# A change to a kernel

A Trainium2 kernel in raw Bass. Each change is traced through the code before it is run; then its result is given, and at the end why.

## The inputs

From the reference program:

~~~python
D_MODEL = 2048
BATCH = 1
SEQ = 256
DEPTH = 1
MEM_LEN = 256
A_HEADS = 6
A_HEAD_DIM = 128
A_KV_RANK = 256
IDX_HEADS = 16
IDX_DIM = 64
TOPK_MAX = 256
Q_BLOCK = 128
B_HEADS = 12
B_KV_HEADS = 2
B_HEAD_DIM = 64
WINDOW = 128
BAND_BLOCK = 128
C_HEADS = 4
C_HEAD_DIM = 128
NUM_BUCKETS = 32
MAX_DISTANCE = 128
EPS = 1e-6
A_WIDTH = A_HEADS * A_HEAD_DIM
B_WIDTH = B_HEADS * B_HEAD_DIM
B_KV_WIDTH = B_KV_HEADS * B_HEAD_DIM
C_WIDTH = C_HEADS * C_HEAD_DIM
N_BRANCH = 3
IN_SIZES = (A_WIDTH, A_KV_RANK, IDX_HEADS * IDX_DIM, IDX_DIM, IDX_HEADS, A_WIDTH,
            B_WIDTH, B_KV_WIDTH, B_KV_WIDTH, B_WIDTH,
            C_WIDTH, C_WIDTH,
            N_BRANCH * D_MODEL)
IN_COLS = sum(IN_SIZES)
N_META = 16
POOL_WIDTH = D_MODEL // 2
POOL_WINDOWS = (2, 4, 8, 16)
N_POOL_GROUPS = len(POOL_WINDOWS)
POOL_GROUP_DIM = POOL_WIDTH // N_POOL_GROUPS
CONV_WIDTH = D_MODEL // 2
CONV_KERNEL = 31
D_FF = 4 * D_MODEL
IN_COLS_2 = POOL_WIDTH + 2 * CONV_WIDTH + 2 * D_MODEL
def setup_inputs(seed=0):
    out = dict(first_inputs(seed))
    for name, value in second_inputs(seed + 1).items():
        if name != "x":
            out[name + "_2"] = value
    return out
def setup_inputs(seed=0):
    import zlib
    import numpy as np
    out = dict(_drawn_inputs(seed))
    spreads = {}
    factors = {'norm_g': 2.907,
     'kv_norm_g': 8.0,
     'idx_k_ln_g': 4.277,
     'idx_k_ln_b': 7.786,
     'q_norm_a': 8.0,
     'k_norm_a': 8.0,
     'q_norm_b': 8.0,
     'k_norm_b': 8.0,
     'sinks_b': 200.0,
     'mem_norm_g': 8.0,
     'q_norm_c': 8.0,
     'k_norm_c': 8.0,
     'gate_bias': 8.0,
     'b_dw_2': 200.0,
     'conv_ln_b_2': 200.0,
     'meta_2': 6.211,
     'g_pre_mix_2': 8.0,
     'pool_scale_2': 8.0,
     'conv_ln_g_2': 64.0,
     'g_post_mix_2': 8.0,
     'g_pre_mlp_2': 8.0,
     'g_post_mlp_2': 8.0}
    for name, (base, spread) in spreads.items():
        noise = np.random.default_rng([zlib.crc32(name.encode()), seed]).standard_normal(out[name].shape)
        drawn = base * np.exp(spread * noise) if base else spread * noise
        out[name] = __import__('jax').numpy.asarray(drawn.astype(out[name].dtype))
    for name, factor in factors.items():
        out[name] = (out[name] * factor).astype(out[name].dtype)
    return out
~~~

## The kernel

This version passes the check below. Parts that the changes do not touch are left out, as marked.

~~~python
import math
from contextlib import ExitStack
import numpy as np
import concourse.bass as bass
from concourse import mybir
F32 = mybir.dt.float32
F32R = mybir.dt.float32r
ALU = mybir.AluOpType
ACT = mybir.ActivationFunctionType
AX = mybir.AxisListType.X
P = 128
D = 2048
KT = D // P
T = 256
META = 16
TM = T + META
A_HEADS, B_HEADS, C_HEADS = 6, 12, 4
IDX_HEADS, IDX_DIM, B_DIM = 16, 64, 64
TOPK = min(256, T // 4)
WINDOW = 128
BUCKETS, MAX_DISTANCE = 32, 128
# ... lines 22 to 26 left out
EPS, LN_EPS = 1e-6, 1e-5
# ... lines 28 to 36 left out
E_AQ, E_CKV, E_IQ = 0, 6, 8
L_AGATE, L_BQ, L_BK, L_BV, L_BGATE, L_CQ, L_CGATE = 0, 6, 12, 13, 14, 20, 24
ROWS0 = [("gate_bias", 48), ("norm_g", 16), ("mem_norm_g", 16), ("g_pre_mix_2", 16), ("g_post_mix_2", 16), ("g_pre_mlp_2", 16)]
ROWS1 = [("g_post_mlp_2", 16), ("pool_scale_2", 8), ("b_dw_2", 8), ("conv_ln_g_2", 8), ("conv_ln_b_2", 8), ("kv_norm_g", 2),
         ("q_norm_a", 1), ("k_norm_a", 1), ("q_norm_c", 1), ("k_norm_c", 1)]
HALF_ROWS = ["q_norm_b", "k_norm_b", "idx_k_ln_g", "idx_k_ln_b"]
DW_ROWS = TAPS * (CONV_W // P)
# ... lines 44 to 47 left out
N0 = sum(n for _, n in ROWS0)
N1 = sum(n for _, n in ROWS1) + len(HALF_ROWS)
PARAM_GROUPS = [(0, N0), (N0, N1), (N0 + N1, DW_ROWS // 2), (N0 + N1 + DW_ROWS // 2, DW_ROWS // 2)]
PARAMS = _at
DVE_TILES = 6
POOL_ORDER = (3, 2, 1, 0)
# ... lines 54 to 69 left out
def repeat(eng, count, unroll, body, chain=None, links=0):
# ... lines 71 to 87 left out
        self.w, self.col0, self.slabs, self.rhs, self.wide, self.cols, self.stride, self.row0 = w, col0, slabs, rhs, wide, cols, stride, row0
# ... lines 89 to 91 left out
        self.steps, self.parts, self.unroll = steps, parts, unroll
# ... lines 93 to 104 left out
def build(nc, A, out):
    ctx = ExitStack()
    with ctx:
        ctx.enter_context(nc.sbuf_tensor("arena", [P, 53200], F32))
        BASE = 16512
        def at(name, kb, shape, dt=F32):
            return nc.alloc_sbuf_tensor_at(name, shape, dt, offset=BASE + int(kb * KB))
        def sem(name):
            return ctx.enter_context(nc.semaphore(name))
# ... lines 114 to 116 left out
        params = at("params", 64, [P, PARAMS])
        ident = at("ident", 66, [P, P])
        ones = at("ones", 66.5, [P, P])
        blocks = at("blocks", 67, [P, P])
        center = at("center", 67.5, [IDX_DIM, P])
        square = at("square", 68, [P, 2, 2 * TM])
        sumsq = at("sumsq", 72.25, [P, 2, TM])
        rstd = at("rstd", 74.5, [P, 2 * T])
        tmp = at("tmp", 76.5, [P, 2, 2 * TM])
        gate = at("gate", 80.75, [P, 2, 2 * TM])
        Z = 85
        hT = at("hT", Z, [P, KT, 2, T], F32R)
        late = at("late", Z + 32, [P, 28, T])
        mem_pair = at("mem_pair", Z + 32, [P, KT, 2, T], F32R)
        mkv = at("mkv", Z + 114, [P, 8, T])
        mem_in = at("mem_in", Z + 64, [P, 2, D])
        x_in = at("x_in", Z + 80, [P, 2, D])
        turned = at("turned", Z + 96, [P, KT, T])
# ... lines 135 to 152 left out
        small = at("small", 65.71875, [P, 72])
# ... lines 154 to 157 left out
        h1 = at("h1", Z, [P, KT, TM])
        uT = at("uT", Z + 17, [P, KT, 2, TM], F32R)
# ... lines 160 to 168 left out
        gate_b = at("gate_b", Z + 102.25, [P, KT, T])
        m_pair = at("m_pair", Z + 17, [P, KT, 2, T], F32R)
        mixed = at("mixed", Z + 52, [P, KT, T])
        u2 = at("u2", Z + 17, [P, KT, 2, T], F32R)
# ... lines 173 to 178 stand in the diff
        relT = at("relT", Z + 2.5, [A_HEADS + B_HEADS, BUCKETS])
        brow = at("brow", Z + 3, [A_HEADS + B_HEADS, 2 * T])
        zrow = at("zrow", Z + 5, [A_HEADS + B_HEADS, 2 * T])
        acc = ctx.enter_context(nc.psum_tensor("acc", [P, 4, 512], F32))
        aux = ctx.enter_context(nc.psum_tensor("aux", [P, 4, 512], F32))
        spill_x = nc.dram_tensor("spill_x", [P, KT, T], F32, kind="Internal").ap()
        NB = A_HEADS + B_HEADS
        bias_dram = nc.dram_tensor("bias_rows", [NB, 2 * T], F32, kind="Internal")
        iw = small[:, 0:32].rearrange("p (t h) -> p t h", t=2)
        negmax = small[:, 32:36].rearrange("p (b t) -> p b t", b=2)
        denom = small[:, 36:40].rearrange("p (b t) -> p b t", b=2)
# ... lines 190 to 195 stand in the diff
        S = {}
        def s(name):
            if name not in S:
                S[name] = sem(name)
            return S[name]
        starts = bucket_starts()
        A = {n: (v[0] if v.shape[0] == 1 else v) for n, v in A.items()}
        def column(name, k=0):
            return params[:, COL[name] + k:COL[name] + k + 1]
        def tiles_of(src, first, n):
            return src[:, first:first + n, :].rearrange("p a t -> p (a t)")
        def norm(src, first, n, mat, inv, group, gain, both=False):
            return (tiles_of(src, first, n), n * T, mat, inv, both, group, COL[gain])
        HEAD_NORMS = [(ikn[:], T, blocks, 1.0 / IDX_DIM, False, ("ikw", 0), COL["idx_k_ln_g"])]
# ... lines 210 to 220 left out
        INDEX_AT = {"early": {21: 0, 22: 2, 25: 4, 26: 6, 29: 8, 30: 10}, "late": {0: 12, 1: 14}}
# ... lines 222 to 224 left out
        HEADS = [("A", h) for h in range(A_HEADS)] + [("C", h) for h in range(C_HEADS)] + [("B", h) for h in range(B_HEADS)]
        HEAD_AT = {"late": {12 + 4 * h: h for h in range(6)},
                   "w_up_a": {4 * h: 6 + h for h in range(11)},
                   "w_up_c": {6 + 4 * h: 17 + h for h in range(5)}}
        META_AT = 8
# ... lines 230 to 236 stand in the diff
            return (0, P) if t == 0 else (P, 3 * P)
        def logits_of(n):
            a, b = (lg, ptb) if HEADS[n][0] == "A" else (lg_bc, ptb_bc)
            width = 4 * P if HEADS[n][0] == "C" else 3 * P
# ... lines 241 to 247 left out
        jobs = {}
# ... lines 249 to 255 left out
        for w, b, slabs, before in (("w_up_a", 0, [3, 3], 0), ("w_up_c", 2, [2, 2], 3), ("w_up_b", 1, [3, 3], 5)):
# ... lines 257 to 276 left out
        for name, job in order:
# ... lines 278 to 305 left out
        def stream(eng, split, name, body=None, chain=None, links=0, beside=None):
# ... lines 307 to 328 left out
        def multiply(pe, job, i, u, beside=None):
            for idx, (p, part, k0, kt, last) in enumerate(job.pieces):
# ... lines 331 to 339 left out
                for j in range(p.cols // P):
                    bk = acc[:, 2 * bank + j, :]
                    for k in range(kt):
# ... lines 343 to 354 left out
                        else:
                            pe.matmul(bk[:, 0:T], low, a, start=False, stop=False, skip_group_check=True)
                            mm = pe.matmul(bk, high, both, start=False, stop=final, skip_group_check=True)
# ... lines 358 to 360 left out
        def group_done(eng, job, i, u, part=0):
            g, bank, last = job.group(i, u, part)
            eng.wait_ge(used, PAIRS + last + 1)
            return acc[:, 2 * bank:2 * bank + 2, :], g
        def folded(name, group):
            return 2 + jobs[name].group0 + group + 1
        def fold(dve, dst, banks):
            return dve.tensor_reduce(dst, banks.rearrange("p j (h t) -> p j t h", h=2), AX, ALU.add)
        block = ctx.enter_context(nc.Block())
        @block.sync
        def _(sp):
# ... lines 372 to 382 stand in the diff
                    sp.dma_start(prow[at_row:at_row + 1, 1, half * 64:half * 64 + 64], A[name].rearrange("(a n) -> a n", a=1)).then_inc(s("params_in"), 16)
                at_row += 1
            taps = A["w_dw_2"].rearrange("t (c n) -> (t c) n", n=P)
            for half in range(2):
# ... lines 387 to 401 stand in the diff
            link = Chain(pool, pool_link)
            link(pool.memset(ones[:], 1.0))
            link(pool.memset(ident[:], 0.0))
            link(pool.affine_select(out=ident[:], in_=ident[:], compare_op=ALU.not_equal, fill=1.0, base=0,
# ... lines 406 to 410 left out
            pool.sem_inc(s("consts"), 1)
            def gather_squares(count, first, width=2 * T, done=0):
                view = sumsq.rearrange("p a t -> p (a t)")[:, 0:width]
                for r in range(count):
                    q = first + r
                    pool.wait_ge(s("squared"), q + 1)
                    if r == 0:
                        pool.tensor_copy(view, square[:, q % 2, 0:width]).then_inc(s("gathered"), 1)
# ... lines 419 to 434 stand in the diff
            pool.dma_start(toep[:], bass.AP(bias_dram, 0, [[1, P], [2 * T, NB], [1, T]])).then_inc(s("toep_in"), 16)
            pool.wait_ge(s("flip_copied"), NB // 2)
            pool.affine_select(out=toep[:], in_=toep[:], compare_op=ALU.is_ge, fill=NEG, base=P,
                               pattern=[[0, NB], [-1, T]], channel_multiplier=1).then_inc(s("toep_masked"), 1)
# ... lines 439 to 469 left out
                def body(i, u):
                    n = steps0 + i
                    pool.wait_ge(s("sig_ready"), n + 1)
                    pool.wait_ge(s("up_ready"), n + 1)
                    d2 = dst[:, bass.ds(i * 2, 2), :].rearrange("p a t -> p (a t)")
                    if add:
                        link(pool.tensor_tensor(gate[:, 1, 0:2 * T], gate[:, 0, 0:2 * T], tmp[:, 1, 0:2 * T], ALU.mult))
                        pool.tensor_tensor(d2, d2, gate[:, 1, 0:2 * T], ALU.add).then_inc(s("merged_step"), 1)
                    else:
                        pool.tensor_tensor(d2, gate[:, 0, 0:2 * T], tmp[:, 1, 0:2 * T], ALU.mult).then_inc(s("merged_step"), 1)
                    if beside:
                        beside(i)
# ... lines 482 to 495 left out
            def add_square(q, parity, first=False):
                pool.wait_ge(s("squared"), q + 1)
                sq = square[:, parity, 0:2 * T].rearrange("p (a t) -> p a t", a=2)
                if first:
                    pool.tensor_copy(sumsq[:, :, META:TM], sq).then_inc(s("gathered"), 1)
                else:
                    pool.wait_ge(s("gathered"), q)
                    pool.tensor_tensor(sumsq[:, :, META:TM], sumsq[:, :, META:TM], sq, ALU.add).then_inc(s("gathered"), 1)
# ... lines 504 to 536 left out
            for q, g in enumerate(POOL_ORDER):
# ... lines 538 to 550 left out
                pool.sem_inc(s("d_ready"), 1)
            conv_taps(8 * TAPS)
            merge("pool_out", m, 24, False)
            for g in range(8):
                pool.wait_ge(s("up_ready"), 32 + g + 1)
                pool.wait_ge(s("gate_b_sig"), g + 1)
                v = tmp[:, g % 2, 0:2 * T]
                link(pool.tensor_tensor(v, v, gate_b[:, 2 * g:2 * g + 2, :].rearrange("p a t -> p (a t)"), ALU.mult))
                d2 = m[:, 2 * g:2 * g + 2, :].rearrange("p a t -> p (a t)")
# ... lines 560 to 565 stand in the diff
            def add_down(q):
                job = jobs[f"w_down{q}"]
                def body(i, u):
                    g = i * job.unroll + u
# ... lines 570 to 617 stand in the diff
                if q is not None:
                    src, width, _, _, _, (job, group), _ = HEAD_NORMS[q]
                    if q == 0:
                        act.wait_ge(s("ik_copied"), 1)
                    act.wait_ge(acc_free, folded(job, group))
                    if q >= 1:
                        act.wait_ge(s("head_stats"), q)
                    act.activation(square[:, 0, 0:width], src, ACT.Square).then_inc(s("head_squared"), 1)
# ... lines 626 to 708 left out
            def square_of(v, parity, q):
                act.wait_ge(s("gathered"), q - 1)
                act.activation(square[:, parity, 0:2 * T].rearrange("p (a t) -> p a t", a=2), v, ACT.Square).then_inc(s("squared"), 1)
# ... lines 712 to 758 left out
            def m_high(g):
                act.wait_ge(s("merged_step"), 32 + g + 1)
                act.activation(m_pair[:, 2 * g:2 * g + 2, 0, :], m[:, 2 * g:2 * g + 2, :], ACT.Copy).then_inc(s("m_high"), 1)
# ... lines 762 to 769 left out
            def sq_mixed(i, u, part):
                g = 2 * i + u
                act.wait_ge(s("mixed"), g + 1)
# ... lines 773 to 794 stand in the diff
                job = jobs[name]
                if beside:
                    for step in range(job.steps):
                        multiply(pe, job, step // job.unroll, step % job.unroll, beside)
                    return
                repeat(pe, job.steps, job.unroll, lambda i, u: multiply(pe, job, i, u))
            def stat(width, gathered):
                pe.wait_ge(s("gathered"), gathered)
                v = sumsq.rearrange("p a t -> p (a t)")
                for a in range(2):
                    mm = pe.matmul(aux[:, 0, 0:width], ones[:], v[:, a * width:(a + 1) * width], start=(a == 0), stop=(a == 1))
                mm.then_inc(s("stats"), 1)
            def stat_wide(width, gathered, lo):
                pe.wait_ge(s("gathered"), gathered)
                for a in range(2):
                    mm = pe.matmul(aux[:, 0, 0:width], ones[:], sumsq[:, a, lo:TM], start=(a == 0), stop=(a == 1))
# ... lines 811 to 838 stand in the diff
                if q is None:
                    return
                _, width, mat, _, both, _, _ = HEAD_NORMS[q]
# ... lines 842 to 844 left out
                if both:
                    for a in range(2):
                        mm = pe.matmul(aux[:, 1, 0:T], mat[:], square[:, 0, a * T:(a + 1) * T], start=(a == 0), stop=(a == 1))
                else:
                    mm = pe.matmul(aux[:, 1, 0:width], mat[:], square[:, 0, 0:width], start=True, stop=True)
                mm.then_inc(s("head_stats"), 1)
            def index_steps(name, n):
                first = stages(INDEX_AT[name], n, 0)
# ... lines 853 to 981 left out
            def layer_norm_sums(n):
                if n == LN_SLAB:
                    pe.wait_ge(s("conv_done"), 1)
                    pe.wait_ge(s("pool_taps"), (8 - DVE_TILES) * TAPS)
                    for k in range(8):
                        mm = pe.matmul(aux[:, 1, 0:T], ones[:], conv[:, k, :], start=(k == 0), stop=(k == 7))
                    mm.then_inc(s("conv_sum"), 1)
                r = n - LN_SLAB - 3
                if 0 <= r < 4:
                    pe.wait_ge(s("conv_sq"), r + 1)
                    for a in range(2):
                        mm = pe.matmul(aux[:, 0, 0:T], ones[:], square[:, r % 2, a * T:(a + 1) * T], start=(r == 0 and a == 0), stop=(r == 3 and a == 1))
                    mm.then_inc(s("conv_squares"), 1)
            products("pool_out", layer_norm_sums)
# ... lines 996 to 1073 stand in the diff
                job = jobs[name]
                def body(i, u, part):
                    banks, _ = group_done(dve, job, i, u)
                    g = i * job.unroll + u
                    ins = fold(dve, dst[:, bass.ds(tile0 + g * 2, 2), :], banks)
                    ins.then_inc(acc_free, 1)
# ... lines 1080 to 1086 stand in the diff
            splitting("ikw", ikw_body)
            def norm_steps(name, n):
                q = stages(NORM_AT[name], n, 1)
                if q is not None:
                    _, width, _, inv, both, _, _ = HEAD_NORMS[q]
# ... lines 1092 to 1095 left out
                    dve.tensor_scalar(rstd[:, 0:w], aux[:, 1, 0:w], inv, EPS, ALU.mult, ALU.add).then_inc(s("head_var"), 1)
# ... lines 1097 to 1099 left out
                src, width, _, _, both, _, gain = HEAD_NORMS[q]
# ... lines 1101 to 1273 left out
            def wo_body(i, u, part):
# ... lines 1275 to 1278 left out
                dve.wait_ge(s("folded"), g + 1)
                dve.sem_inc(acc_free, 1)
            def meta_step(n):
# ... lines 1282 to 1285 left out
                sqm = gate[:, 0, 0:KT * META]
                link(dve.tensor_tensor(sqm.rearrange("p (k t) -> p k t", k=KT), h1[:, :, 0:META], h1[:, :, 0:META], ALU.mult))
                link(dve.memset(sumsq[:, 1, 0:META], 0.0))
                dve.tensor_reduce(sumsq[:, 0, 0:META], sqm.rearrange("p (k t) -> p t k", k=KT), AX, ALU.add).then_inc(s("meta_sums"), 1)
# ... lines 1290 to 1296 stand in the diff
                g = 2 * i + u
                link(dve.tensor_copy(glu[:, 2 * g:2 * g + 2, TAPS - 1 - META:], banks[:, :, 0:TM]))
                dve.sem_inc(s("values_moved"), 1)
                dve.sem_inc(acc_free, 1)
            def gates_body(i, u, part):
                dve.wait_ge(s("glu_sig"), 2 * i + u + 1)
                dve.sem_inc(acc_free, 1)
            def pools_body(i, u, part):
                banks, _ = group_done(dve, jobs["pools"], i, u)
# ... lines 1306 to 1410 left out
            def mixed_body(i, u, part):
                banks, _ = group_done(dve, jobs["w_o_2"], i, u)
                g = 2 * i + u
                fold(dve, mixed[:, bass.ds(2 * g, 2), :], banks).then_inc(s("mixed"), 1)
                dve.wait_ge(s("mixed"), g + 1)
# ... lines 1416 to 1428 stand in the diff
                    banks, _ = group_done(dve, job, i, u)
                    g = i * job.unroll + u
                    v = tmp[:, u, 0:2 * T].rearrange("p (a t) -> p a t", a=2)
                    link(fold(dve, v, banks))
                    dve.sem_inc(acc_free, 1)
                    f = tmp[:, u, 0:2 * T]
                    link(dve.scalar_tensor_tensor(out=f, in0=f, scalar=0.0, in1=f, op0=ALU.max, op1=ALU.mult))
                    hi, lo = f_pair[:, bass.ds(g * 2, 2), 0, :], f_pair[:, bass.ds(g * 2, 2), 1, :]
                    link(dve.tensor_copy(hi, v))
                    dve.tensor_tensor(lo, v, hi.bitcast(F32), ALU.subtract).then_inc(s("f_ready"), 1)
                return body
            def down_body(q):
                job = jobs[f"w_down{q}"]
                def body(i, u, part):
                    banks, _ = group_done(dve, job, i, u)
                    g = i * job.unroll + u
                    dve.wait_ge(s("down_added"), 8 * q + g)
                    fold(dve, tmp[:, u, 0:2 * T].rearrange("p (a t) -> p a t", a=2), banks).then_inc(s("down"), 1)
                    dve.wait_ge(s("down"), 8 * q + g + 1)
                    dve.sem_inc(acc_free, 1)
                return body
            for q in range(4):
# ... lines 1451 to 1461 stand in the diff
          "w_pool_out_2", "w_dw_2", "b_dw_2", "conv_ln_g_2", "conv_ln_b_2", "w_conv_out_2", "w_o_2", "g_post_mix_2",
          "g_pre_mlp_2", "w_up_2", "w_down_2", "g_post_mlp_2"]
def kernel(**inputs):
# ... lines 1465 to 1475 left out
~~~

## The check

Each version is built for the chip and then run in the instruction-level simulator with its race detector on. The run must end, and the outputs must be finite and agree with the reference within bounds. A version can fail by a data race, a semaphore race, a deadlock, NaN or inf, wrong values, a read of memory that it has not written, or a refusal by the build. The simulator fills memory that was never written with NaN and refuses most reads of bytes that still belong to an earlier tile.

## Change 1, to the kernel above

~~~diff
--- before.py
+++ after.py
@@ -173,6 +173,7 @@
         f_pair = at("f_pair", Z + 84, [P, KT, 2, T], F32R)
         y = at("y", Z + 52, [P, KT, T])
         rows_out = at("rows_out", Z + 68, [P, 2, D])
+        rows_h = at("rows_h", Z + 17, [P, 2, D])
         prow = at("prow", Z, [P, 4, P])
         meta_in = at("meta_in", Z + 17, [META, D])
         relb = at("relb", Z + 2, [BUCKETS, A_HEADS + B_HEADS])
@@ -190,6 +191,7 @@
         top8 = small[:, 40:56].rearrange("p (t e) -> p t e", t=2)
         sinks = small[:, 56:68]
         esink = small[:, 68:72].rearrange("p (b t) -> p b t", b=2)
+        inv_ms, out_ms, out_scale = small[:, 0:2], small[:, 2:4], small[:, 4:6]
         landed = [sem(f"landed{s}") for s in range(STAGES)]
         issued, high_done, split_done, used, acc_free = sem("issued"), sem("high_done"), sem("split_done"), sem("used"), sem("acc_free")
         act_link, dve_link, pool_link = sem("act_link"), sem("dve_link"), sem("pool_link")
@@ -230,7 +232,9 @@
         SILU_AT = 48
         def stages(table, n, lag):
             return table.get(n - lag)
-        WIDTHS = [T, T, TM, T, T, T, T]
+        RSTD = [rstd[:, T:2 * T], rstd[:, 0:T], rstd[:, 0:TM], rstd[:, 0:T], rstd[:, 0:T]]
+        X_AT = 0
+        X_NORM_AT = 9
         def head_cols(kind, t):
             if kind == "C":
                 return t * T, (t + 1) * T
@@ -372,11 +376,10 @@
             def rows(name):
                 v = A[name]
                 return v.rearrange("(a n) -> a n", n=P)
-            at_row = 0
             for group, members in enumerate((ROWS0, ROWS1)):
                 at_row = 0
                 for name, n in members:
-                    sp.dma_start(prow[at_row:at_row + n, group, :], rows(name)).then_inc(s("params_in"), 16)
+                    sp.dma_start(prow[at_row:at_row + n, group, :], rows(name)).then_inc(s("params0_in") if group == 0 else s("params_in"), 16)
                     at_row += n
             for name in HALF_ROWS:
                 for half in range(2):
@@ -387,15 +390,13 @@
                 sp.dma_start(prow[0:DW_ROWS // 2, 2 + half, :], taps[half * DW_ROWS // 2:(half + 1) * DW_ROWS // 2, :]).then_inc(s("params_in"), 16)
             sp.dma_start(relb[:], A["rel_bias"]).then_inc(s("params_in"), 16)
             sp.dma_start(sinks, A["sinks_b"].partition_broadcast(P)).then_inc(s("sinks_in"), 16)
-            sp.dma_start(mem_in[:], A["mem"].rearrange("(t p) d -> p t d", p=P)).then_inc(s("mem_in"), 16)
-            sp.dma_start(x_in[:], A["x"].rearrange("(t p) d -> p t d", p=P)).then_inc(s("x_in"), 16)
             for name in names:
                 job = jobs[name]
                 repeat(sp, job.steps, job.unroll, lambda i, u: [load_slab(sp, job, i, u, idx) for idx in range(job.S)])
-            for r in range(4):
-                sp.wait_ge(s("rows_ready"), 2 * r + 2)
-                for t in range(2):
-                    sp.dma_start(out[0, t * P:(t + 1) * P, r * 512:(r + 1) * 512], rows_out[:, t, r * 512:(r + 1) * 512]).then_inc(s("stored"), 16)
+            for e in range(8):
+                r, t = e // 2, e % 2
+                sp.wait_ge(s("rows_ready"), e + 1)
+                sp.dma_start(out[0, t * P:(t + 1) * P, r * 512:(r + 1) * 512], rows_out[:, t, r * 512:(r + 1) * 512]).then_inc(s("stored"), 16)
             sp.wait_ge(s("stored"), 16 * 8)
         @block.gpsimd
         def _(pool):
@@ -419,16 +420,16 @@
                     else:
                         pool.wait_ge(s("gathered"), q)
                         pool.tensor_tensor(view, view, square[:, q % 2, 0:width], ALU.add).then_inc(s("gathered"), 1)
+            gather_squares(8, 0)
             pool.wait_ge(s("bias_rows"), 1)
             pool.dma_start(bias_dram.ap(), brow[:]).then_inc(s("bias_out"), 16)
-            gather_squares(8, 0)
             pool.wait_ge(s("stats"), 1)
             gather_squares(8, 8)
             pool.wait_ge(s("turned_pe"), 16)
             link(pool.memset(flip[:], 0.0))
             pool.affine_select(out=flip[:], in_=flip[:], compare_op=ALU.not_equal, fill=1.0, base=1 - P,
                                pattern=[[1, P]], channel_multiplier=1).then_inc(s("flip_made"), 1)
-            pool.wait_ge(s("turned_done"), 16)
+            pool.wait_ge(s("turned_done"), 8)
             pool.dma_start(spill_x, turned[:]).then_inc(s("x_out"), 16)
             pool.wait_ge(s("bias_out"), 16)
             pool.wait_ge(used, PAIRS + jobs["ikw"].slab0)
@@ -560,6 +561,10 @@
                 pool.tensor_tensor(d2, d2, v, ALU.add).then_inc(s("merged_step"), 1)
             for g in range(8):
                 add_square(24 + g, g % 2, g == 0)
+            for r in range(8):
+                pool.wait_ge(s("h2_part"), r + 1)
+                v = h1[:, 2 * r:2 * r + 2, META:TM]
+                pool.tensor_tensor(v, v, gate[:, r % 2, 0:2 * T].rearrange("p (a t) -> p a t", a=2), ALU.add).then_inc(s("h2"), 1)
             pool.wait_ge(s("stats"), 4)
             for g in range(8):
                 add_square(32 + g, g % 2, g == 0)
@@ -570,48 +575,68 @@
                     pool.wait_ge(s("down"), q * 8 + g + 1)
                     d2 = y[:, bass.ds(g * 2, 2), :].rearrange("p a t -> p (a t)")
                     pool.tensor_tensor(d2, d2, tmp[:, u, 0:2 * T], ALU.add).then_inc(s("down_added"), 1)
-                repeat(pool, job.steps, job.unroll, body)
-            pool.wait_ge(s("h2"), 16)
+                    if q == 3 and g >= 1:
+                        add_square(40 + g - 1, (g - 1) % 2, g == 1)
+                if q < 3:
+                    repeat(pool, job.steps, job.unroll, body)
+                    return
+                pool.wait_ge(s("h2_sums"), 1)
+                for g in range(job.steps):
+                    body(g // 2, g % 2)
+                add_square(47, 1)
+            pool.wait_ge(s("h2"), 8)
+            pool.wait_ge(s("h2_part"), 8)
             pool.memset(y[:], 0.0).then_inc(s("y_zero"), 1)
             pool.wait_ge(s("y_zero"), 1)
             pool.sem_inc(s("down_added"), 1)
             for q in range(4):
                 add_down(q)
-            pool.wait_ge(s("stats"), 5)
-            for g in range(8):
-                add_square(40 + g, g % 2, g == 0)
         @block.scalar
         def _(act):
             def rounding(name, body=None, beside=None):
                 stream(act, round_high, name, body, beside=beside)
             std = [0]
+            for v, dst, name in ((A["mem"], mem_in, "mem_in"), (A["x"], x_in, "x_in")):
+                for c in range(4):
+                    cols = slice(c * 512, (c + 1) * 512)
+                    act.dma_start(dst[:, :, cols], v[:, cols].rearrange("(t p) d -> p t d", p=P)).then_inc(s(f"{name}{c}"), 16)
             def root():
+                r = RSTD[std[0]]
                 std[0] += 1
                 act.wait_ge(s("variance"), std[0])
-                act.activation(rstd[:, 0:WIDTHS[std[0] - 1]], rstd[:, 0:WIDTHS[std[0] - 1]], ACT.Sqrt).then_inc(s("root"), 1)
-            def high_parts(pair, width, first, sl=slice(None)):
+                act.activation(r, r, ACT.Sqrt).then_inc(s("root"), 1)
+            def high_part(pair, width, first, r):
+                act.wait_ge(s("scaled"), first + r + 1)
+                act.activation(pair[:, 2 * r:2 * r + 2, 0, :], tmp[:, r % 2, 0:2 * width].rearrange("p (a t) -> p a t", a=2),
+                               ACT.Copy).then_inc(s("pair_high"), 1)
+            def high_parts(pair, width, first):
                 for r in range(8):
-                    act.wait_ge(s("scaled"), first + r + 1)
-                    act.activation(pair[:, 2 * r:2 * r + 2, 0, :], tmp[:, r % 2, 0:2 * width].rearrange("p (a t) -> p a t", a=2),
-                                   ACT.Copy).then_inc(s("pair_high"), 1)
-            for e in range(16):
-                act.wait_ge(s("turned_pe"), e + 1)
-                if e == 8:
-                    act.wait_ge(s("pair_ready"), 8)
-                act.activation(turned[:, 2 * (e % 8):2 * (e % 8) + 2, :], aux[:, e % 4, :].rearrange("p (a t) -> p a t", a=2),
-                               ACT.Copy).then_inc(s("turned_done"), 1)
+                    high_part(pair, width, first, r)
+            def square_turned(e):
                 if e >= 2:
                     act.wait_ge(s("gathered"), e - 1)
-                act.activation(square[:, e % 2, 0:2 * T], aux[:, e % 4, :], ACT.Square).then_inc(s("squared"), 1)
-                if e == 7:
-                    root()
-                    high_parts(mem_pair, T, 0)
-                    act.wait_ge(s("stats"), 1)
-            root()
-            high_parts(hT, T, 8)
+                act.activation(square[:, e % 2, 0:2 * T], aux[:, 1 + e % 3, :], ACT.Square).then_inc(s("squared"), 1)
+            for e in range(8):
+                act.wait_ge(s("turned_pe"), e + 1)
+                square_turned(e)
+                high_part(mem_pair, T, 0, e)
             for n in range(PAIRS):
                 round_high(act, jobs["mem_kv"], 0, 0, n)
-            rounding("mem_kv")
+            def beside_mem(n):
+                if n == 1:
+                    root()
+                if 0 <= n - X_AT < 8:
+                    e = n - X_AT
+                    act.wait_ge(s("turned_pe"), 8 + e + 1)
+                    act.activation(turned[:, 2 * e:2 * e + 2, :], aux[:, 1 + (8 + e) % 3, :].rearrange("p (a t) -> p a t", a=2),
+                                   ACT.Copy).then_inc(s("turned_done"), 1)
+                    square_turned(8 + e)
+                if n == X_NORM_AT:
+                    root()
+                if 0 <= n - X_NORM_AT - 1 < 4:
+                    for r in (2 * (n - X_NORM_AT - 1), 2 * (n - X_NORM_AT - 1) + 1):
+                        high_part(hT, T, 8, r)
+            rounding("mem_kv", beside=beside_mem)
             rounding("ikw")
             def norm_steps(name, n):
                 q = stages(NORM_AT[name], n, 0)
@@ -773,22 +798,38 @@
                 square_of(mixed[:, bass.ds(2 * g, 2), :], u, 24 + g)
             rounding("w_o_2", sq_mixed)
             root()
-            for g in range(8):
-                act.wait_ge(s("h2"), 2 * g + 2)
-                square_of(h1[:, 2 * g:2 * g + 2, META:TM], g % 2, 32 + g)
-            root()
-            high_parts(u2, T, 24)
+            for r in range(8):
+                act.wait_ge(s("h2"), r + 1)
+                act.wait_ge(s("pair_ready"), 24 + max(r - 1, 0))
+                for a in range(2):
+                    k = 2 * r + a
+                    act.activation(tmp[:, r % 2, a * T:(a + 1) * T], h1[:, k, META:TM], ACT.Copy, scale=column("g_pre_mlp_2", k)).then_inc(s("mlp_scaled"), 1)
+                act.wait_ge(s("mlp_scaled"), 2 * r + 2)
+                act.activation(u2[:, 2 * r:2 * r + 2, 0, :], tmp[:, r % 2, 0:2 * T].rearrange("p (a t) -> p a t", a=2), ACT.Copy).then_inc(s("pair_high"), 1)
+            def square_residual(n):
+                if n < 8:
+                    square_of(h1[:, 2 * n:2 * n + 2, META:TM], n % 2, 32 + n)
+            def finish_down(g):
+                act.wait_ge(s("down_added"), 1 + 24 + g + 1)
+                square_of(y[:, 2 * g:2 * g + 2, :], g % 2, 40 + g)
+                act.wait_ge(s("squared"), 41 + g)
+                for k in (2 * g, 2 * g + 1):
+                    act.activation(y[:, k, :], y[:, k, :], ACT.Copy, scale=column("g_post_mlp_2", k)).then_inc(s("y_scaled"), 1)
+            def last_down(i, u, part):
+                if 2 * i + u >= 1:
+                    finish_down(2 * i + u - 1)
+            def residual_rows(n):
+                if n % 3 == 0 and n < 24:
+                    e = n // 3
+                    r, t = e // 2, e % 2
+                    act.wait_ge(s("h_turned"), e + 1)
+                    act.activation(rows_h[:, t, r * 512:(r + 1) * 512], aux[:, e % 4, :], ACT.Copy).then_inc(s("h_rows"), 1)
             for q in range(4):
-                rounding(f"w_up{q}")
-                rounding(f"w_down{q}")
-            for g in range(8):
-                act.wait_ge(s("down_added"), 33)
-                square_of(y[:, 2 * g:2 * g + 2, :], g % 2, 40 + g)
-            root()
-            for e in range(8):
-                act.wait_ge(s("out_turned"), e + 1)
-                r, t = e // 2, e % 2
-                act.activation(rows_out[:, t, r * 512:(r + 1) * 512], aux[:, e % 4, :], ACT.Copy).then_inc(s("rows_ready"), 1)
+                rounding(f"w_up{q}", beside=square_residual if q == 0 else None)
+                rounding(f"w_down{q}", last_down if q == 3 else None, residual_rows if q == 3 else None)
+            finish_down(7)
+            act.wait_ge(s("out_var"), 1)
+            act.activation(out_ms, out_ms, ACT.Sqrt).then_inc(s("out_root"), 1)
         @block.tensor
         def _(pe):
             def products(name, beside=None):
@@ -811,28 +852,35 @@
                 mm.then_inc(s("stats"), 1)
             pe.sem_inc(used, PAIRS)
             pe.wait_ge(s("consts"), 1)
-            pe.wait_ge(s("params_in"), 16 * (len(ROWS0) + len(ROWS1) + 2 * len(HALF_ROWS) + 3))
-            for q, (c0, n) in enumerate(PARAM_GROUPS):
-                pe.transpose(aux[:, q, 0:n], prow[0:n, q, :], ident[0:n, 0:n])
-            pe.transpose(aux[0:NB, 1, P:P + BUCKETS], relb[:], ident[0:BUCKETS, 0:BUCKETS]).then_inc(s("params_turned"), 1)
-            pe.wait_ge(s("params_copied"), 5)
-            for e in range(16):
-                src = mem_in if e < 8 else x_in
-                if e == 0:
-                    pe.wait_ge(s("mem_in"), 16)
-                if e == 8:
-                    stat(T, 8)
-                    pe.wait_ge(s("variance"), 1)
-                    pe.wait_ge(s("x_in"), 16)
-                if e >= 4:
-                    pe.wait_ge(s("squared"), e - 3)
+            pe.wait_ge(s("params0_in"), 16 * len(ROWS0))
+            pe.transpose(aux[:, 0, 0:N0], prow[0:N0, 0, :], ident[0:N0, 0:N0]).then_inc(s("params_turned"), 1)
+            def turn(src, name, e):
+                pe.wait_ge(s(f"{name}{e % 8 // 2}"), 16)
+                if e >= 3:
+                    pe.wait_ge(s("squared"), e - 2)
+                    pe.wait_ge(s("scaled"), min(e - 2, 8))
                 for k in range(2):
                     for t in range(2):
                         kt = 2 * (e % 8) + k
-                        mm = pe.transpose(aux[:, e % 4, (2 * k + t) * P:(2 * k + t + 1) * P], src[:, t, kt * P:(kt + 1) * P], ident[:])
+                        mm = pe.transpose(aux[:, 1 + e % 3, (2 * k + t) * P:(2 * k + t + 1) * P], src[:, t, kt * P:(kt + 1) * P], ident[:])
                 mm.then_inc(s("turned_pe"), 1)
-            stat(T, 16)
-            products("mem_kv")
+            for e in range(8):
+                turn(mem_in, "mem_in", e)
+            def beside_mem(n):
+                if n == 0:
+                    pe.wait_ge(s("params_in"), 16 * (len(ROWS1) + 2 * len(HALF_ROWS) + 3))
+                    pe.wait_ge(s("params_copied"), 1)
+                    for q, (c0, w) in enumerate(PARAM_GROUPS[1:]):
+                        pe.transpose(aux[:, 0, q * P:q * P + w], prow[0:w, 1 + q, :], ident[0:w, 0:w])
+                    pe.transpose(aux[0:NB, 0, 3 * P:3 * P + BUCKETS], relb[:], ident[0:BUCKETS, 0:BUCKETS]).then_inc(s("params_turned"), 1)
+                    pe.wait_ge(s("params_copied"), 5)
+                    stat(T, 8)
+                if 0 <= n - X_AT < 8:
+                    turn(x_in, "x_in", 8 + n - X_AT)
+                if n == X_NORM_AT:
+                    pe.wait_ge(s("variance"), 1)
+                    stat(T, 16)
+            products("mem_kv", beside_mem)
             products("ikw")
             def norm_steps(name, n):
                 q = stages(NORM_AT[name], n, 1)
@@ -996,78 +1044,122 @@
             for name in ("conv_out", "w_o_2"):
                 products(name)
             stat_wide(T, 32, META)
-            pe.wait_ge(s("variance"), 5)
-            stat_wide(T, 40, META)
+            def token_sums(bank, gathered):
+                pe.wait_ge(s("gathered"), gathered)
+                for t in range(2):
+                    for a in range(2):
+                        mm = pe.matmul(bank[:, t:t + 1], sumsq[:, a, META + t * P:META + (t + 1) * P], ones[:, 0:1], start=(a == 0), stop=(a == 1))
+                return mm
+            def residual_rows(n):
+                if n % 3 == 0 and n < 24:
+                    e = n // 3
+                    r, t = e // 2, e % 2
+                    if e >= 4:
+                        pe.wait_ge(s("h_rows"), e - 3)
+                    for k in range(4):
+                        mm = pe.transpose(aux[:, e % 4, k * P:(k + 1) * P], h1[:, 4 * r + k, META + t * P:META + (t + 1) * P], ident[:])
+                    mm.then_inc(s("h_turned"), 1)
             for q in range(4):
                 products(f"w_up{q}")
-                products(f"w_down{q}")
-            stat_wide(T, 48, META)
-            pe.wait_ge(s("variance"), 7)
-            for e in range(8):
+                if q == 0:
+                    pe.wait_ge(s("variance"), 5)
+                    token_sums(aux[:, 0, :], 40).then_inc(s("h2_sums"), 1)
+                products(f"w_down{q}", residual_rows if q == 3 else None)
+            def turn_result(e):
                 r, t = e // 2, e % 2
-                pe.wait_ge(s("final"), 4 * r + 4)
+                pe.wait_ge(s("y_scaled"), 4 * r + 4)
                 if e >= 4:
                     pe.wait_ge(s("rows_ready"), e - 3)
                 for k in range(4):
                     mm = pe.transpose(aux[:, e % 4, k * P:(k + 1) * P], y[:, 4 * r + k, t * P:(t + 1) * P], ident[:])
                 mm.then_inc(s("out_turned"), 1)
+            pe.wait_ge(s("h_rows"), 8)
+            for e in range(4):
+                turn_result(e)
+            pe.wait_ge(acc_free, folded("w_down3", 7))
+            token_sums(acc[:, 0, :], 48).then_inc(s("out_sums"), 1)
+            for e in range(4, 8):
+                turn_result(e)
         @block.vector
         def _(dve):
             link = Chain(dve, dve_link)
             dve.sem_inc(split_done, STAGES)
             dve.sem_inc(acc_free, 2)
             dve.wait_ge(s("params_turned"), 1)
-            for q, (c0, n) in enumerate(PARAM_GROUPS):
-                dve.tensor_copy(params[:, c0:c0 + n], aux[:, q, 0:n]).then_inc(s("params_copied"), 1)
-            link(dve.tensor_copy(relT[:], aux[0:NB, 1, P:P + BUCKETS]))
-            dve.sem_inc(s("params_copied"), 1)
-            dve.wait_ge(s("params_copied"), 5)
-            dve.wait_ge(s("consts"), 1)
-            for b in range(BUCKETS):
-                lo = T - starts[b + 1]
-                hi = T - starts[b] if b else 2 * T
-                mm = dve.tensor_scalar(brow[:, lo:hi], zrow[:, lo:hi], relT[:, b:b + 1], None, ALU.add)
-            mm.then_inc(s("bias_rows"), 1)
-            link(dve.tensor_scalar(center[:, 0:64], ident[0:64, 0:64], 1.0 / IDX_DIM, None, ALU.subtract))
-            dve.sem_inc(s("center"), 1)
-            dve.tensor_scalar(center[:, 64:128], ident[0:64, 0:64], 1.0 / IDX_DIM, None, ALU.subtract).then_inc(s("center"), 1)
+            dve.tensor_copy(params[:, 0:N0], aux[:, 0, 0:N0]).then_inc(s("params_copied"), 1)
+            dve.wait_ge(s("params_copied"), 1)
+            def other_params():
+                dve.wait_ge(s("params_turned"), 2)
+                for q, (c0, n) in enumerate(PARAM_GROUPS[1:]):
+                    dve.tensor_copy(params[:, c0:c0 + n], aux[:, 0, q * P:q * P + n]).then_inc(s("params_copied"), 1)
+                dve.tensor_copy(relT[:], aux[0:NB, 0, 3 * P:3 * P + BUCKETS]).then_inc(s("params_copied"), 1)
+                dve.wait_ge(s("params_copied"), 5)
+                bias_rows()
+            def bias_rows():
+                dve.wait_ge(s("consts"), 1)
+                for b in range(BUCKETS):
+                    lo = T - starts[b + 1]
+                    hi = T - starts[b] if b else 2 * T
+                    mm = dve.tensor_scalar(brow[:, lo:hi], zrow[:, lo:hi], relT[:, b:b + 1], None, ALU.add)
+                mm.then_inc(s("bias_rows"), 1)
+                for half in range(2):
+                    dve.tensor_scalar(center[:, half * 64:half * 64 + 64], ident[0:64, 0:64], 1.0 / IDX_DIM, None, ALU.subtract).then_inc(s("center"), 1)
             stat_n = [0]
-            def inverse_std(width, inv_d, eps, src=None):
-                q = stat_n[0]
+            def variance(width, inv_d, eps, src=None):
+                r = RSTD[stat_n[0]]
                 stat_n[0] += 1
                 if src is None:
                     dve.wait_ge(s("stats"), src_stats[0] + 1)
                     src_stats[0] += 1
                     src = aux[:, 0, 0:width]
-                r = rstd[:, 0:width]
                 dve.tensor_scalar(r, src, inv_d, eps, ALU.mult, ALU.add).then_inc(s("variance"), 1)
-                dve.wait_ge(s("root"), q + 1)
+            def inverse_root():
+                r = RSTD[stat_n[0] - 1]
+                dve.wait_ge(s("root"), stat_n[0])
                 link(dve.reciprocal(r, r))
+            def inverse_std(width, inv_d, eps, src=None):
+                variance(width, inv_d, eps, src)
+                inverse_root()
             src_stats = [0]
-            def normalize(src, pair, width, gain, first):
-                def low(r):
-                    dve.wait_ge(s("pair_high"), first + r + 1)
-                    dve.tensor_tensor(pair[:, 2 * r:2 * r + 2, 1, :], tmp[:, r % 2, 0:2 * width].rearrange("p (a t) -> p a t", a=2),
-                                      pair[:, 2 * r:2 * r + 2, 0, :].bitcast(F32), ALU.subtract).then_inc(s("pair_ready"), 1)
+            def low_part(pair, width, first, r):
+                dve.wait_ge(s("pair_high"), first + r + 1)
+                dve.tensor_tensor(pair[:, 2 * r:2 * r + 2, 1, :], tmp[:, r % 2, 0:2 * width].rearrange("p (a t) -> p a t", a=2),
+                                  pair[:, 2 * r:2 * r + 2, 0, :].bitcast(F32), ALU.subtract).then_inc(s("pair_ready"), 1)
+            def scale_tiles(src, width, gain, first, r, by=None):
+                dve.wait_ge(s("pair_ready"), first + max(r - 1, 0))
+                for a in range(2):
+                    k = 2 * r + a
+                    dst = tmp[:, r % 2, a * width:(a + 1) * width]
+                    if by is None:
+                        ins = dve.tensor_scalar(dst, src(k), column(gain, k), None, ALU.mult)
+                    else:
+                        ins = dve.scalar_tensor_tensor(out=dst, in0=src(k), scalar=column(gain, k), in1=by, op0=ALU.mult, op1=ALU.mult)
+                    if a == 0:
+                        ins.then_inc(s("scaled_half"), 1)
+                    else:
+                        dve.wait_ge(s("scaled_half"), first + r + 1)
+                        ins.then_inc(s("scaled"), 1)
+            def normalize(src, pair, width, gain, first, by):
                 for r in range(8):
-                    dve.wait_ge(s("pair_ready"), first + max(r - 1, 0))
-                    for a in range(2):
-                        k = 2 * r + a
-                        ins = dve.scalar_tensor_tensor(out=tmp[:, r % 2, a * width:(a + 1) * width], in0=src(k), scalar=column(gain, k),
-                                                       in1=rstd[:, 0:width], op0=ALU.mult, op1=ALU.mult)
-                        if a == 0:
-                            ins.then_inc(s("scaled_half"), 1)
-                        else:
-                            dve.wait_ge(s("scaled_half"), first + r + 1)
-                            ins.then_inc(s("scaled"), 1)
+                    scale_tiles(src, width, gain, first, r, by)
                     if r >= 1:
-                        low(r - 1)
-                low(7)
-            inverse_std(T, 1.0 / D, EPS)
-            normalize(lambda k: turned[:, k, :], mem_pair, T, "mem_norm_g", 0)
-            inverse_std(T, 1.0 / D, EPS)
-            dve.wait_ge(s("bias_out"), 16)
-            normalize(lambda k: turned[:, k, :], hT, T, "norm_g", 8)
+                        low_part(pair, width, first, r - 1)
+                low_part(pair, width, first, 7)
+            for e in range(8):
+                dve.wait_ge(s("squared"), e + 1)
+                if e >= 2:
+                    dve.wait_ge(s("pair_ready"), e - 1)
+                for a in range(2):
+                    ins = dve.tensor_scalar(tmp[:, e % 2, a * T:(a + 1) * T], aux[:, 1 + e % 3, a * T:(a + 1) * T],
+                                            column("mem_norm_g", 2 * e + a), None, ALU.mult)
+                    if a == 0:
+                        ins.then_inc(s("scaled_half"), 1)
+                    else:
+                        dve.wait_ge(s("scaled_half"), e + 1)
+                        ins.then_inc(s("scaled"), 1)
+                if e >= 1:
+                    low_part(mem_pair, T, 0, e - 1)
+            low_part(mem_pair, T, 0, 7)
             def splitting(name, body, links=0, beside=None):
                 stream(dve, subtract_low, name, body, link, links, beside)
             def fold_into(name, dst, tile0=0, done=None):
@@ -1080,7 +1172,30 @@
                 return body
             for n in range(PAIRS):
                 subtract_low(dve, jobs["mem_kv"], 0, 0, n)
-            splitting("mem_kv", fold_into("mem_kv", mkv))
+            def mem_kv_body(i, u, part):
+                banks, _ = group_done(dve, jobs["mem_kv"], i, u)
+                g = 2 * i + u
+                link(fold(dve, mkv[:, 2 * g:2 * g + 2, :], banks))
+                for k in (2 * g, 2 * g + 1):
+                    link(dve.tensor_tensor(mkv[:, k, :], mkv[:, k, :], rstd[:, T:2 * T], ALU.mult))
+                dve.sem_inc(acc_free, 1)
+            def beside_mem(n):
+                if n == 0:
+                    other_params()
+                    variance(T, 1.0 / D, EPS)
+                if n == 1:
+                    inverse_root()
+                if n == X_NORM_AT:
+                    inverse_std(T, 1.0 / D, EPS)
+                    dve.wait_ge(s("bias_out"), 16)
+                if 0 <= n - X_NORM_AT - 1 < 4:
+                    for r in (2 * (n - X_NORM_AT - 1), 2 * (n - X_NORM_AT - 1) + 1):
+                        scale_tiles(lambda k: turned[:, k, :], T, "norm_g", 8, r, rstd[:, 0:T])
+                        if r >= 1:
+                            low_part(hT, T, 8, r - 1)
+                if n == X_NORM_AT + 5:
+                    low_part(hT, T, 8, 7)
+            splitting("mem_kv", mem_kv_body, beside=beside_mem)
             def ikw_body(i, u, part):
                 banks, _ = group_done(dve, jobs["ikw"], i, u)
                 dve.tensor_reduce(ikw[:], banks[:, 0, :].rearrange("p (h t) -> p t h", h=2), AX, ALU.add).then_inc(acc_free, 1)
@@ -1290,7 +1405,7 @@
             splitting("w_o", wo_body, beside=meta_step)
             dve.wait_ge(s("residual"), 2 + 8)
             inverse_std(TM, 1.0 / D, EPS)
-            normalize(lambda k: h1[:, k, :], uT, TM, "g_pre_mix_2", 16)
+            normalize(lambda k: h1[:, k, :], uT, TM, "g_pre_mix_2", 16, rstd[:, 0:TM])
             link(dve.memset(glu[:, :, 0:TAPS - 1 - META], 0.0))
             def values_body(i, u, part):
                 banks, _ = group_done(dve, jobs["values"], i, u)
@@ -1416,13 +1531,22 @@
                 dve.sem_inc(acc_free, 1)
             splitting("w_o_2", mixed_body)
             inverse_std(T, 1.0 / D, EPS)
-            for k in range(KT):
-                v = tmp[:, k % 2, 0:T]
-                link(dve.scalar_tensor_tensor(out=v, in0=mixed[:, k, :], scalar=column("g_post_mix_2", k), in1=rstd[:, 0:T], op0=ALU.mult, op1=ALU.mult))
-                dve.tensor_tensor(h1[:, k, META:TM], h1[:, k, META:TM], v, ALU.add).then_inc(s("h2"), 1)
-            inverse_std(T, 1.0 / D, EPS)
-            dve.wait_ge(s("h2"), 16)
-            normalize(lambda k: h1[:, k, META:TM], u2, T, "g_pre_mlp_2", 24)
+            for r in range(8):
+                if r >= 2:
+                    dve.wait_ge(s("h2"), r - 1)
+                for a in range(2):
+                    k = 2 * r + a
+                    ins = dve.scalar_tensor_tensor(out=gate[:, r % 2, a * T:(a + 1) * T], in0=mixed[:, k, :], scalar=column("g_post_mix_2", k),
+                                                   in1=rstd[:, 0:T], op0=ALU.mult, op1=ALU.mult)
+                    if a == 0:
+                        ins.then_inc(s("h2_half"), 1)
+                    else:
+                        dve.wait_ge(s("h2_half"), r + 1)
+                        ins.then_inc(s("h2_part"), 1)
+                if r >= 2:
+                    low_part(u2, T, 24, r - 2)
+            low_part(u2, T, 24, 6)
+            low_part(u2, T, 24, 7)
             def up_body(q):
                 job = jobs[f"w_up{q}"]
                 def body(i, u, part):
@@ -1451,11 +1575,24 @@
                 splitting(f"w_up{q}", up_body(q), 3)
                 splitting(f"w_down{q}", down_body(q))
                 dve.wait_ge(s("down_added"), 1 + 8 * q + 8)
-            inverse_std(T, 1.0 / D, EPS)
-            for k in range(KT):
-                v = tmp[:, k % 2, 0:T]
-                link(dve.scalar_tensor_tensor(out=v, in0=y[:, k, :], scalar=column("g_post_mlp_2", k), in1=rstd[:, 0:T], op0=ALU.mult, op1=ALU.mult))
-                dve.tensor_tensor(y[:, k, :], h1[:, k, META:TM], v, ALU.add).then_inc(s("final"), 1)
+                if q == 0:
+                    dve.wait_ge(s("h2_sums"), 1)
+                    link(dve.tensor_scalar(inv_ms, aux[:, 0, 0:2], 1.0 / D, EPS, ALU.mult, ALU.add))
+                    link(dve.reciprocal(inv_ms, inv_ms))
+            dve.wait_ge(s("out_sums"), 1)
+            link(dve.tensor_scalar(out_ms, acc[:, 0, 0:2], 1.0 / D, None, ALU.mult))
+            link(dve.tensor_tensor(out_ms, out_ms, inv_ms, ALU.mult))
+            link(dve.tensor_tensor(out_ms, out_ms, inv_ms, ALU.mult))
+            dve.tensor_scalar(out_ms, out_ms, EPS, None, ALU.add).then_inc(s("out_var"), 1)
+            dve.wait_ge(s("out_root"), 1)
+            link(dve.reciprocal(out_ms, out_ms))
+            link(dve.tensor_tensor(out_scale, out_ms, inv_ms, ALU.mult))
+            for e in range(8):
+                r, t = e // 2, e % 2
+                cols = slice(r * 512, (r + 1) * 512)
+                dve.wait_ge(s("out_turned"), e + 1)
+                dve.scalar_tensor_tensor(out=rows_out[:, t, cols], in0=aux[:, e % 4, :], scalar=out_scale[:, t:t + 1], in1=rows_h[:, t, cols],
+                                         op0=ALU.mult, op1=ALU.add).then_inc(s("rows_ready"), 1)
 _NAMES = ["x", "mem", "norm_g", "w_in", "kv_norm_g", "w_kv_up", "idx_k_ln_g", "idx_k_ln_b", "q_norm_a", "k_norm_a",
           "q_norm_b", "k_norm_b", "sinks_b", "mem_norm_g", "w_mem_kv", "q_norm_c", "k_norm_c", "w_up_a", "w_up_b",
           "w_up_c", "gate_bias", "w_o", "rel_bias", "meta_2", "g_pre_mix_2", "w_in_2", "w_pool_grp_2", "pool_scale_2",
~~~

### Trace

1. The hunks in order.
 - Names: `rows_h` at Z+17; `inv_ms`, `out_ms`, `out_scale` in `small[:, 0:6]`; `RSTD` of five views replaces `WIDTHS`.
 - SP: `params0_in` split off, input loads removed, eight stores waiting on `rows_ready` e+1.
 - Pool: first gather precedes the bias DMA; `turned_done` wait is 8; Pool performs the `h2` adds; down sums merge into `w_down3`.
 - ACT: four column DMAs per input; x work moves beside `mem_kv`; u2 high parts, residual squares, `finish_down`, `rows_h`.
 - PE: bank 0 for parameters and stats, banks 1 to 3 for turns; `token_sums`, `residual_rows`, `turn_result`.
 - DVE: mem lows, deferred `rstd` multiply on `mkv`, x norm beside `mem_kv`, `gate` parts, final per-token scale.

2. Parameters. `params0_in` gets 6 increments of 16 and PE waits for 96. The rest is 10 + 8 + 2 taps + 1 relb = 21, equal to `len(ROWS1) + 2*len(HALF_ROWS) + 3`. N1 is 54+4 = 58, taps 124 each; columns 0..57, 128..251, 256..379, 384..415 fit bank 0. The second set waits `params_copied` 1, and `stat` waits 5 (1+3+1). Both gains used early, `mem_norm_g` and `norm_g`, are in ROWS0. Closed.

3. Can a turn overwrite a bank still being read? Turn e uses bank 1+e%3. At e=3, bank 1, the waits are `squared` 1 and `scaled` 1, which cover e=0 on ACT and DVE. At e=8, bank 3, previous user 5: `squared` 6, `scaled` 6. At e=10, bank 2, previous 7: both 8. At e=11 the previous is x turn 8: `squared` 9, and ACT issues the `turned` copy before that square on its strict FIFO. DVE reads a bank only after `squared` e+1, so ACT and DVE do not meet in it. Closed.

4. mem chain. DVE e=2 waits `pair_ready` 1, so tmp slot 0 is free; ACT `high_part` e waits `scaled` e+1; `low_part` waits `pair_high` e+1. Pool gathers 8 before waiting for `bias_rows`, which DVE produces later at n=0. With the old order Pool would have blocked the gathers, so the move is needed. No cycle.

5. Beside `mem_kv`. PE n=0 turns parameters, waits for copies, sends stats 1, then turn 8. DVE n=0 copies and writes variance 1; ACT n=0 needs `turned_pe` 9, n=1 the root. At n=9 PE waits `variance` 1 and `gathered` 16; ACT made square 15 at n=7. DVE n=9 needs `stats` 2, ACT root needs variance 2. At n=10..13 DVE scales r=0..7, low 7 at n=14. `mkv` has 8 tiles, four groups; the index needs n to reach 14, which the omitted job lines decide. The new `hT` writes over `brow` wait through `bias_out`.

6. Is `turned` overwritten while DVE still reads it at n=13? Pool's next write is `toep`, gated only by `used`. No `x_out` wait stands between the spill and that DMA, so an overlap with `turned` would already have raced with the spill in the passing version. Its omitted address therefore lies elsewhere. Pool's `turned_done` 8 now matches eight x copies; mem no longer writes `turned`.

7. Roots: mem uses rstd[T:2T], x 0:T, then TM, T, T. Calls for h2 and final are gone on both engines: five variances, five roots. rstd[T:2T] is consumed by `mem_kv_body` before any head norm on the same DVE queue. `stats` reaches 4 at `w_o_2`, and Pool's wait of 4 still fits.

8. Residual. DVE writes `gate[:, r % 2]`; for r=2 it waits `h2` 1, for r=7 `h2` 6, which frees parity. Pool waits `h2_part` r+1. ACT r=2 waits `pair_ready` 25, made by low 0 in DVE's r=2 trip after `h2` 1 and `pair_high` 25. ACT's r=0 needs only `h2` 1. Last: lows 6 and 7 after the loop. Pool's memset of `y` over `mixed` waits `h2_part` 8. Closed.

9. ACT uses `ACT.Copy` with `scale=column(...)`, a [P,1] pointer. The Trainium skill's ScalarE page gives scale as an immediate or a per-partition pointer, and speaks of special operand handling for Copy without forbidding it. Some doubt remains.

10. Algebra of the removed norm. u2 is h1·g without 1/rms; relu squared makes y larger by ms+eps, so the true y is y·inv_ms. `out_ms` becomes mean(y²)·inv_ms²+EPS, square root, reciprocal, times inv_ms. Squares are taken before the post gain: `finish_down` waits `squared` 41+g before scaling in place. mem: a per-token rstd commutes with the product, and `mkv` holds tokens along the free axis. Values agree.

11. `token_sums`: lhsT sumsq [128,128] at columns 16..143 and 144..271, rhs [128,1], out column t. The t=1 start clears the bank's bits, but column 0 has finished, and the skill's PSUM page says bits, not data, are cleared. Bank 0 of aux is guarded by `variance` 5, acc bank 0 by `folded("w_down3", 7)`. Pool overwrites sumsq for 40 only after `h2_sums`.

12. `w_down3`. Does Pool deadlock with ACT? Pool g=1 adds, then waits `squared` 41; ACT's step 1 body runs finish_down(0), needing `down_added` 26, already sent after g=0. The last is finish_down(7) with add_square(47). DVE g waits only for adds through g-1. No cycle is shown.

13. `rows_h` spans Z+17..33 over u2, read by `w_up3`. PE transposes follow those matmuls in order and ACT waits `h_turned`. e=4..7 wait `h_rows` 1..4; n=21 is the last trigger. `turn_result` waits `h_rows` 8; first four need `y_scaled` 4 and 8, the last four wait `rows_ready` after `out_sums`. DVE's read of `rows_h` follows through `out_turned`.

14. Forecast. No fault is established. The riskiest new access is PE's reuse of aux banks 1 to 3 under two readers, closed by `squared` e-2 with `scaled` min(e-2, 8). Left-over doubt: the scaled Copy, the semaphore total and the omitted stream lookahead. A pass is expected.

Verdict before the run: it passes the check (chance of passing: 77 in 100).

### Result

The version passed the check.

## Why change 1 passed

A near version failed with a semaphore race:

~~~text
SemaphoreRace: PE (I-6479) waits for semaphore $165 mem_in >= 16, which can be met by Activation (I-3563) (incremented it to 16) and also by Activation (I-3566) (incremented it to 64): on hardware the wait may pass after either.
~~~

From that version to this one:

~~~diff
--- before.py
+++ after.py
@@ -600,5 +600,5 @@
                 for c in range(4):
                     cols = slice(c * 512, (c + 1) * 512)
-                    act.dma_start(dst[:, :, cols], v[:, cols].rearrange("(t p) d -> p t d", p=P)).then_inc(s(name), 16)
+                    act.dma_start(dst[:, :, cols], v[:, cols].rearrange("(t p) d -> p t d", p=P)).then_inc(s(f"{name}{c}"), 16)
             def root():
                 r = RSTD[std[0]]
@@ -856,5 +856,5 @@
             pe.transpose(aux[:, 0, 0:N0], prow[0:N0, 0, :], ident[0:N0, 0:N0]).then_inc(s("params_turned"), 1)
             def turn(src, name, e):
-                pe.wait_ge(s(name), 16 * ((e % 8) // 2 + 1))
+                pe.wait_ge(s(f"{name}{e % 8 // 2}"), 16)
                 if e >= 3:
                     pe.wait_ge(s("squared"), e - 2)
@@ -1147,5 +1147,5 @@
                 low_part(pair, width, first, 7)
             for e in range(8):
-                dve.wait_ge(s("turned_pe"), e + 1)
+                dve.wait_ge(s("squared"), e + 1)
                 if e >= 2:
                     dve.wait_ge(s("pair_ready"), e - 1)
~~~

Most at risk were the input loads, now split into four column DMAs per input, all issued by ACT with no wait between them. The passing version gives each its own semaphore: `.then_inc(s(f"{name}{c}"), 16)`. `turn` waits on the one it needs: `pe.wait_ge(s(f"{name}{e % 8 // 2}"), 16)`. Turn e reads tiles 2(e%8) and 2(e%8)+1, so columns 256(e%8) to 256(e%8)+255. These lie in the 512-column chunk (e%8)//2: e=0 and 1 in chunk 0, e=6 and 7 in chunk 3.

The near version raised one `mem_in` for all four loads and waited for `16 * ((e % 8) // 2 + 1)`. Its message names the pair: PE's wait for 16 can be met by I-3563, which took it to 16, or by I-3566, which took it to 64. The likely reading is first and last mem chunk, so PE could transpose a chunk that had not landed. The third differing line, DVE's wait on `squared` instead of `turned_pe`, has no part in this message: it puts DVE's read of a turn bank after ACT's.

The rule is in the message and in the Trainium skill's DMA page: DMAs complete out of order, increments of two in flight can fill one count, so one semaphore per transfer in flight where a wait counts only some of them. `params_in` and `params0_in` are also shared, but PE waits for their full totals, 16*21 = 336 and 96, which no subset can reach. The harm on a chip was not run.

The trace in hindsight. The forecast was right, but no step decided the real risk: step 1 listed "four column DMAs per input" and no later step tested their waits. Step 14 named the aux banks as riskiest instead.

Step 6 is loose in "gated only by `used`": the `toep` DMA also stands behind `pool.wait_ge(s("bias_out"), 16)`, though not behind `x_out`. Its argument holds only where the two DMAs' packets on the same bytes can fall in different rings, since within one ring a later write comes after an earlier read. Step 8 is false in "ACT's r=0 needs only `h2` 1": it also waits `pair_ready` 24, already met after uT. Step 12 is false in "DVE g waits only for adds through g-1": `down_added` starts at 1, so 24+g means adds through g-2.

Steps 5, 6 and 13 lean on left-out lines: job steps, the address of `toep`, the stream. The pass settles, for build and simulator, the scaled Copy, the semaphore total and the lookahead doubt.

To carry over. When a change splits one DMA into several unordered ones, check that each wait for a part has its own semaphore; a shared one is safe only if every increment that the wait does not count is ordered after the wait or after the increments that it counts, as with a wait on the full total of all its DMAs, which leaves none uncounted.
